# A change to a kernel

A Trainium2 kernel in Tile for eight cores. Each change is traced through the code before it is run; then its result is given, and at the end why.

## The inputs

From the reference program:

~~~python
D_MODEL = 1024
BATCH = 1
SEQ = 1024
DEPTH = 1
DEC_BATCH = 1
DEC_SEQ = 256
PAST_LEN = 128
GRID_W = 64
N_HEADS = 8
HEAD_DIM = 64
ATTN_WIDTH = N_HEADS * HEAD_DIM
CONV_WIDTH = D_MODEL - ATTN_WIDTH
WIN_H_MAX = 8
WIN_W = 16
Q_COL_BLOCK = 16
K_COL_BLOCK = Q_COL_BLOCK + WIN_W
D_FF = 2816
PROJ_WIDTH = 3 * ATTN_WIDTH + 3 * CONV_WIDTH + 2 * D_MODEL
DEEPNORM_ALPHA = (2 * DEPTH) ** 0.25
DEEPNORM_BETA = (8 * DEPTH) ** -0.25
LN_EPS = 1e-5
kernel_name = 'hybrid_natten_shortconv_deepnorm_encoder'
_first_inputs = setup_float32
_narrow_inputs = setup_float32
~~~

The reference program's inputs, by name, type and shape, before any split over the cores:

~~~text
x_prompt: bfloat16 [1, 1024, 1024]
x_sample: bfloat16 [1, 256, 1024]
w_in: bfloat16 [1, 1024, 5120]
b_in: bfloat16 [1, 5120]
attn_rpb: bfloat16 [1, 8, 15, 31]
sc_conv_w: bfloat16 [1, 3, 512]
sc_conv_b: bfloat16 [1, 512]
w_br_attn: bfloat16 [1, 512, 1024]
w_br_conv: bfloat16 [1, 512, 1024]
w_o: bfloat16 [1, 1024, 1024]
b_o: bfloat16 [1, 1024]
ln1_g: bfloat16 [1, 1024]
ln1_b: bfloat16 [1, 1024]
ffn_w_up: bfloat16 [1, 1024, 5632]
ffn_b_up: bfloat16 [1, 5632]
ffn_conv_w: bfloat16 [1, 3, 5632]
ffn_conv_b: bfloat16 [1, 5632]
ffn_w_down: bfloat16 [1, 2816, 1024]
ffn_b_down: bfloat16 [1, 1024]
ln2_g: bfloat16 [1, 1024]
ln2_b: bfloat16 [1, 1024]
~~~

## The kernel

This version passes the check below. Lines that stand in the diff are not repeated here, as marked.

~~~python
import numpy as np
import concourse.bass as bass
from concourse import mybir
from concourse.masks import make_identity
BF = mybir.dt.bfloat16
F32 = mybir.dt.float32
OP = mybir.AluOpType
ACT = mybir.ActivationFunctionType
ALPHA = 2.0 ** 0.25
EPS = 1e-5
AXES = ("core_a", "core_b", "hbm")
NEG = -1e30
def input_shard_spec():
    return {
        "x_prompt": (None, AXES, None),
        "x_sample": (None, AXES, None),
        "attn_rpb": (None, AXES, None, None),
        "sc_conv_w": (None, None, AXES),
        "sc_conv_b": (None, AXES),
    }
def kernel(tc, ins, outs):
    nc = tc.nc
    pid = nc.partition_id()
    D = 1024
    KD = 8
    FF = 2816
    HT = 164
    xp = ins["x_prompt"][0]
    xs = ins["x_sample"][0]
    w_in = ins["w_in"][0]
    b_in = ins["b_in"][0]
    w_up = ins["ffn_w_up"][0]
    w_dn = ins["ffn_w_down"][0]
    qj = np.arange(64)
    js = np.clip(qj - 8, 0, 48)
    valid = (qj[None, :] >= js[:, None]) & (qj[None, :] < js[:, None] + 16)
    mask_np = np.where(valid, 0.0, NEG).astype(np.float32)
    mask_c = nc.inline_tensor(np.concatenate([mask_np, mask_np], 0), "attn_mask")
    pp = np.arange(128)
    tok_c = nc.inline_tensor(np.concatenate(
        [np.where(pp[:, None] % t == pp[None, :] % t, t / 128.0, 0.0) for t in (64, 32)], 1).astype(np.float32),
        "token_mean")
    edge_np = np.ones((8, 4), np.float32)
    edge_np[0, 0] = edge_np[0, 2] = 0.0
    edge_np[7, 1] = edge_np[7, 3] = 0.0
    edge_c = nc.inline_tensor(edge_np, "edge_mask")
    rpb_pad = nc.dram_tensor("rpb_pad", [64, 15, 128], BF)
    from contextlib import ExitStack
    with ExitStack() as es:
        es.enter_context(tc.manual_schedule())
        P1 = es.enter_context(tc.sbuf_pool(name="p1", bufs=1))
        PE = es.enter_context(tc.sbuf_pool(name="pe", bufs=1))
        PW = es.enter_context(tc.sbuf_pool(name="pw", bufs=11))
        PR = es.enter_context(tc.sbuf_pool(name="pr", bufs=2))
        PH = es.enter_context(tc.sbuf_pool(name="ph", bufs=3))
        PS = es.enter_context(tc.psum_pool(name="ps", bufs=5))
        PT = es.enter_context(tc.psum_pool(name="pt", bufs=3))
        cursor = {"early": 0, "late": 0}
        def shared(when, shape, dt, name):
            size = int(np.prod(shape[1:])) * (4 if dt == F32 else 2)
            off = cursor[when]
            cursor[when] = off + (size + 127) // 128 * 128
            return PE.tile(shape, dt, name=name, offset=off)
        def mm_bank():
            return PS.tile([128, 512], F32, name="mmb")
        def tr_bank(shape, dt):
            return PT.tile(shape, dt, name="trb")
        ident = P1.tile([128, 128], BF, name="ident")
        make_identity(nc, ident[:])
        ones = P1.tile([128, 128], BF, name="ones")
        nc.vector.memset(ones[:], 1.0 / D)
        half = P1.tile([128, 1], F32, name="half")
        nc.vector.memset(half[:], -0.5)
        ones_f = P1.tile([128, 1], F32, name="ones_f")
        nc.vector.memset(ones_f[:], 1.0)
        q = nc.gpsimd
        def wslot(shape):
            return PW.tile(shape, BF, name="wslot")
        xpn = shared("early", [128, D], BF, "xpn")
        xsn = shared("early", [32, D], BF, "xsn")
        nc.sync.dma_start(out=xpn[:], in_=xp)
        nc.sync.dma_start(out=xsn[:], in_=xs)
        rp = shared("early", [15, 128], BF, "rp")
        nc.vector.memset(rp[:], 0.0)
        rows = [shared("early", [128, 128], BF, f"rows{i}") for i in range(4)]
        for r in rows[::-1]:
            nc.vector.memset(r[:], 0.0)
        rA = shared("early", [128, 10, KD, 64], BF, "rA")
        rB = shared("early", [128, 10, KD, 64], BF, "rB")
        rS = shared("early", [128, 10, KD, 32], BF, "rS")
# ... lines 91 to 104 stand in the diff
        rowload(rows[0], 88, 16, b_in[3072:5120])
        rowload(rows[0], 104, 8, ins["b_o"][0])
        rowload(rows[0], 112, 8, ins["ln1_g"][0])
        rowload(rows[0], 120, 8, ins["ln1_b"][0])
        rowload(rows[0], 0, 44, ins["ffn_b_up"][0])
        rowload(rows[0], 44, 44, cw[0])
        rowload(rows[1], 0, 44, cw[1])
# ... lines 112 to 119 stand in the diff
        xo = P1.tile([128, KD, HT], BF, name="xo")
# ... lines 121 to 129 stand in the diff
            nc.vector.tensor_copy(sxA[:], tb[:, :, 0:64])
            nc.vector.tensor_copy(sxB[:], tb[:, :, 64:128])
            tbs = tr_bank([128, KD, 32], BF)
            for k in range(KD):
                nc.tensor.transpose(tbs[:, k, :], xsn[:, k * 128:(k + 1) * 128], ident[0:32, 0:32])
            nc.vector.tensor_copy(sxS[:], tbs[:])
            incs = [cc.remote_dma_broadcast_einops(d, s_[:], remote_sem=sem, repeat="R p k t -> S p R k t")
# ... lines 137 to 144 stand in the diff
        nc.vector.tensor_copy(xo[:, :, 131:163], sxS[:])
        Tn = shared("early", [128, 8, 64], BF, "Tn")
        Ts = shared("early", [128, 16, 64], BF, "Ts")
# ... lines 148 to 167 stand in the diff
        wbc = ins["w_br_conv"][0].rearrange("(r p) c -> p r c", p=64)
        for s in range(2):
            w = wslot([128, 8, 512])
            nc.sync.dma_start(out=w[0:64], in_=wba[:, :, s * 512:(s + 1) * 512])
            nc.sync.dma_start(out=w[64:128], in_=wbc[:, :, s * 512:(s + 1) * 512])
            wbr.append(w)
        wo = []
        w_o_k = ins["w_o"][0].rearrange("(k p) c -> p k c", p=128)
        for s in range(2):
            w = wslot([128, KD, 512])
            nc.sync.dma_start(out=w[:], in_=w_o_k[:, :, s * 512:(s + 1) * 512])
            wo.append(w)
        wu = []
        w_up_k = w_up.rearrange("(k p) c -> p k c", p=128)
        for s in range(11):
            w = wslot([128, KD, 512])
            nc.sync.dma_start(out=w[:, :, 0:256], in_=w_up_k[:, :, s * 256:(s + 1) * 256])
            nc.sync.dma_start(out=w[:, :, 256:512], in_=w_up_k[:, :, FF + s * 256:FF + (s + 1) * 256])
            wu.append(w)
        wd = []
        w_dn_k = w_dn.rearrange("(k p) c -> p k c", p=128)
        for s in range(6):
            n = 4 if s < 5 else 2
            w = wslot([128, 4, D])
            nc.sync.dma_start(out=w[:, 0:n, :], in_=w_dn_k[:, 4 * s:4 * s + n, :])
            wd.append(w)
        cols = P1.tile([128, 512], F32, name="cols")
        def columns(i):
            tb = tr_bank([128, 128], BF)
            nc.tensor.transpose(tb[:], rows[i][:], ident[:])
# ... lines 198 to 211 stand in the diff
        za = shared("early", [128, 1284], BF, "za")
        for c0 in (0, 1025, 1026, 1283):
            nc.gpsimd.memset(z[64:128, c0:c0 + 1], 0.0)
        def part(ap, c):
            if c == 2:
                return ap[:, 1024:1280].rearrange("p (r t) -> p r t", t=32)
            return ap[:, 0:1024].rearrange("p (r h t) -> p r h t", h=2, t=64)[:, :, c, :]
        for c in range(3):
            src = (rA, rB, rS)[c]
            n = 512 if c < 2 else 256
# ... lines 222 to 237 stand in the diff
            if c == 1:
                nc.vector.tensor_copy(xo[:, :, 0:1], rB[:, bass.ds(pv, 1), :, 63:64].rearrange("p r k t -> p (r k) t"))
            if c == 2:
# ... lines 241 to 258 stand in the diff
        cc = a2a.enter_context(tc.collective(replica_groups=[list(range(8))], shared_outs=[recv[:]], sems=1))
        nc.gpsimd.memset(send[:, 0, 0:1], 0.0)
        nc.gpsimd.memset(send[:, 7, 129:130], 0.0)
        nc.gpsimd.memset(send[:, 0, 130:131], 0.0)
        nc.gpsimd.memset(send[:, 7, 163:164], 0.0)
        cs = lambda i: cols[64:128, c_sc + i:c_sc + i + 1]
        zb, ze = z[64:128], za[64:128, 1:1283]
        gp_ = nc.gpsimd
        gp_.tensor_scalar(ze, zb[:, 1:1283], cs(1), cs(3), OP.mult, OP.add)
        zt = shared("early", [128, 1284], BF, "zt")[64:128, 1:1283]
        for tap in (0, 2):
            gp_.tensor_scalar(zt, zb[:, tap:tap + 1282], cs(tap), None, OP.mult)
            gp_.tensor_tensor(ze, ze, zt, OP.add)
        gp_.tensor_tensor(send[64:128, :, 1:129], za[64:128, 1:1025].rearrange("p (s t) -> p s t", t=128),
                          gbT[:, 0:1024].rearrange("p (s t) -> p s t", t=128), OP.mult)
        gp_.tensor_tensor(send[64:128, :, 131:163], za[64:128, 1027:1283].rearrange("p (s t) -> p s t", t=32),
                          gbT[:, 1024:1280].rearrange("p (s t) -> p s t", t=32), OP.mult)
        def halos(eng, p0):
            s = send[p0:p0 + 64]
            eng.tensor_copy(s[:, 0:7, 129:130], s[:, 1:8, 1:2])
            eng.tensor_copy(s[:, 1:8, 0:1], s[:, 0:7, 128:129])
            eng.tensor_copy(s[:, 0:7, 163:164], s[:, 1:8, 131:132])
            eng.tensor_copy(s[:, 1:8, 130:131], s[:, 0:7, 162:163])
        halos(gp_, 64)
        st = P1.tile([128, 40], F32, name="st")
        for i in (0, 1, 2):
            columns(i)
        gh = P1.tile([128, 16], F32, name="gh")
        nc.vector.tensor_scalar(gh[:], cols[:, c_bg:c_bg + 16], 0.5, None, OP.mult)
        tg = P1.tile([128, 16, HT], F32, name="tg")
        gates = iter(range(16))
        def gate():
            m = next(gates, None)
            if m is None:
                return
            pb = mm_bank()
            w = wg[m // 4]
            for k in range(KD):
# ... lines 297 to 302 stand in the diff
            i0, i1, prompt = blocks[n]
            nk = 512 if prompt else 256
            win = [min(max(i - 4, 0), 8) if prompt else 0 for i in (i0, i1)]
            tb0 = 0 if prompt else 1024
            bases = [w - i + 7 for w, i in zip(win, (i0, i1))]
            if bases[0] == bases[1]:
                assert bases[0] == 3
                table = Tn[:, 0:nk // 64, :]
            else:
                table = Ts[:, bases[0]:bases[0] + nk // 64, :]
            sb = mm_bank()
            for h, i in enumerate((i0, i1)):
                k0 = tb0 + 64 * win[h]
                nc.tensor.matmul(sb[64 * h:64 * h + 64, 0:nk], lhsT=qT[:, tb0 + 64 * i:tb0 + 64 * i + 64],
                                 rhs=kT[:, k0:k0 + nk], start=True, stop=True)
            s1 = PR.tile([128, 512], F32, name="s1")
            nm = st[:, 4 * n:4 * n + 1]
            nc.vector.tensor_tensor_reduce(s1[:, 0:nk], sb[:, 0:nk], table.rearrange("p a b -> p (a b)"),
                                           -1.0, 3e38, OP.add, OP.min, nm)
            pr = PR.tile([128, 512], BF, name="pr")
            sm = st[:, 4 * n + 1:4 * n + 2]
            nc.scalar.activation(pr[:, 0:nk], s1[:, 0:nk], ACT.Exp, bias=nm, scale=-1.0, accum_out=sm)
            state[n] = (win, nk, pr, sm)
        def normed(n):
            win, nk, pr, sm = state[n]
            rs = st[:, 4 * n + 2:4 * n + 3]
            nc.vector.reciprocal(rs, sm)
            pn = PR.tile([128, 512], BF, name="pn")
            nc.vector.tensor_scalar(pn[:, 0:nk], pr[:, 0:nk], rs, None, OP.mult)
            state[n] = (win, nk, pn)
        def turned(n):
            win, nk, pn = state[n]
            tb = tr_bank([128, 4, 128], BF)
            nch = nk // 128
            for c in range(nch):
                nc.tensor.transpose(tb[:, c, :], pn[:, c * 128:(c + 1) * 128], ident[:])
            pT = PR.tile([128, 4, 128], BF, name="pT")
            nc.vector.tensor_copy(pT[:, 0:nch, :], tb[:, 0:nch, :])
            state[n] = (win, nch, pT)
        def values(n):
            win, nch, pT = state.pop(n)
            i0, i1, prompt = blocks[n]
            yb = tr_bank([64, 128], F32)
            for h in range(2):
                for c in range(nch):
                    if not prompt:
                        vi = 15 + c
                    elif win[h] % 2 == 0:
                        vi = win[h] // 2 + c
                    else:
                        vi = 8 + (win[h] - 1) // 2 + c
                    nc.tensor.matmul(yb[:, 64 * h:64 * h + 64], lhsT=Vn[:, vi, :],
                                     rhs=pT[:, c, 64 * h:64 * h + 64], start=c == 0, stop=c == nch - 1)
            if prompt:
                nc.scalar.copy(send[0:64, i0 // 2, 1:129], yb[:])
            else:
# ... lines 359 to 377 stand in the diff
        cc.wait_inc(rsem, inc, acquire=[recv[:]])
# ... lines 379 to 387 stand in the diff
            pc = mm_bank()
            w = wbr[m // 4]
            ms = slice((m % 4) * 128, (m % 4) * 128 + 128)
            for r in range(8):
                nc.tensor.matmul(pa[:, 0:HT], lhsT=w[0:64, r, ms], rhs=recv[0:64, r, :], start=r == 0, stop=r == 7)
                nc.tensor.matmul(pc[:, 0:HT], lhsT=w[64:128, r, ms], rhs=recv[64:128, r, :], start=r == 0, stop=r == 7)
            m1 = PR.tile([128, HT], F32, name="m1")
            m2 = PR.tile([128, HT], F32, name="m2")
# ... lines 396 to 433 stand in the diff
        pq = tr_bank([128, 512], F32)
        nc.scalar.activation(dummy[:, 1:2], tg[:, 15, 0:1], ACT.Square)
        nc.scalar.activation(dummy[:, 2:3], dummy[:, 1:2], ACT.Sqrt)
        def mixed(pb, m):
            nc.vector.scalar_tensor_tensor(y[:, m, :], pb[:, 0:HT], 0.5, xa[:, m, :], OP.mult, OP.add)
            nc.scalar.activation(ysq[:, m, :], y[:, m, :], ACT.Square)
        def stats(k):
            nc.tensor.matmul(pm[:, 0:HT], lhsT=ones[:], rhs=y[:, k, :], start=k == 0, stop=k == KD - 1)
            nc.tensor.matmul(pq[:, 0:HT], lhsT=ones[:], rhs=ysq[:, k, :], start=k == 0, stop=k == KD - 1)
        pbs = [mm_bank() for _ in range(4)]
        for k in range(KD):
            for m in range(4):
                nc.tensor.matmul(pbs[m][:, 0:HT], lhsT=wo[0][:, k, m * 128:m * 128 + 128],
                                 rhs=mT[:, k, :], start=k == 0, stop=k == KD - 1)
        for m in range(4):
            mixed(pbs[m], m)
        for m in range(4, 8):
            pb = mm_bank()
            for k in range(KD):
                nc.tensor.matmul(pb[:, 0:HT], lhsT=wo[1][:, k, (m % 4) * 128:(m % 4) * 128 + 128],
                                 rhs=mT[:, k, :], start=k == 0, stop=k == KD - 1)
            mixed(pb, m)
            if m >= 5:
                for k in range(2 * (m - 5), 2 * (m - 4)):
                    stats(k)
        stats(6)
        stats(7)
        msq = shared("late", [128, HT], F32, "msq")
        var = shared("late", [128, HT], F32, "var")
        rstd = shared("late", [128, HT], BF, "rstd")
        nmr = shared("late", [128, HT], BF, "nmr")
        nc.scalar.activation(msq[:], pm[:, 0:HT], ACT.Square)
        nc.vector.scalar_tensor_tensor(var[:], pq[:, 0:HT], EPS, msq[:], OP.add, OP.subtract)
        nc.vector.tensor_scalar(var[:], var[:], EPS, None, OP.max)
# ... lines 468 to 482 stand in the diff
            w, mi = wu[m // 2], m % 2
            for gv in range(2):
                for k in range(KD) if outer is None else [outer]:
                    nc.tensor.matmul(banks[gv], lhsT=w[:, k, gv * 256 + mi * 128:gv * 256 + mi * 128 + 128],
                                     rhs=x1[:, k, :], start=k == 0, stop=k == KD - 1)
        def taps(m, banks):
            u1 = PH.tile([128, 2, 162], BF, name="u1")
            for gv in range(2):
                c = m + 22 * gv
                nc.scalar.activation(u1[:, gv, :], banks[gv][:, 1:163], ACT.Identity,
                                     bias=cbias[:, 2, c:c + 1], scale=col(c_w1 + c))
            e = ed[:, m:m + 23:22, :]
            for c0, st_, e0 in ((0, 130, 0), (127, 34, 1)):
                sl = u1[:, :, c0:c0 + st_ + 1:st_]
                gp_.tensor_tensor(sl, sl, e[:, :, e0:4:2], OP.subtract)
            live[m] = (banks, u1)
        def other_taps(m):
            banks, u1 = live[m]
            ac = PR.tile([128, 2, 162], BF, name="ac")
            h = PH.tile([128, 2, 162], BF, name="hh")
            for gv in range(2):
                c = m + 22 * gv
                nc.vector.scalar_tensor_tensor(ac[:, gv, :], banks[gv][:, 0:162], col(c_w0 + c), u1[:, gv, :],
                                               OP.mult, OP.add)
                nc.vector.scalar_tensor_tensor(h[:, gv, :], banks[gv][:, 2:164], col(c_w2 + c), ac[:, gv, :],
                                               OP.mult, OP.add)
            live[m] = h
        def glu(m):
            h = live.pop(m)
            gl = PR.tile([128, 162], BF, name="gl")
            nc.scalar.activation(gl[:], h[:, 0, :], ACT.Gelu_apprx_tanh)
            gp_.tensor_tensor(hT[:, m, :], gl[:], h[:, 1, :], OP.mult)
        first = [[mm_bank()[:, 0:HT] for _ in range(2)] for _ in range(2)]
        for k in range(KD):
            for m in range(2):
                up(m, first[m], k)
        for m in range(22 + 2):
            if m < 22:
                if m < 2:
                    banks = first[m]
                else:
                    b = mm_bank()
                    banks = [b[:, 0:HT], b[:, 256:256 + HT]]
                    up(m, banks)
                taps(m, banks)
            if 1 <= m < 23:
                other_taps(m - 1)
            if m >= 2:
                glu(m - 2)
            if 4 <= m < 4 + KD:
                for k in (m - 4,):
                    gp_.tensor_scalar(xa1[:, k, :], y[:, k, :], ag[:, k:k + 1], ag[:, 8 + k:9 + k], OP.mult, OP.add)
        o0 = outs[0][0].rearrange("(r b t) c -> t r b c", b=2, t=64)
        o1 = outs[1][0].rearrange("(r t) c -> t r c", t=32)
        groups = [(0, 64, 512, 0), (64, 64, 512, 0), (130, 32, 256, 1)]
        accs = []
        for t0, tk, n, v in groups:
            acc = tr_bank([128, n], F32)
            per = n // 128
            for k in range(KD):
                j = k // per
                nc.tensor.matmul(acc[tk * j:tk * j + tk, (k % per) * 128:(k % per) * 128 + 128],
                                 lhsT=xa1[:, k, t0 + 1:t0 + 1 + tk], rhs=ident[:],
                                 start=k % per == 0, stop=False, tile_position=(0, tk * j))
            accs.append(acc)
        outp = [wslot([128, 8, n]) for _, _, n, _ in groups]
        mvs = []
        def down(gi, ks):
            t0, tk, n, v = groups[gi]
            for k in ks:
                for j in range(D // n):
# ... lines 554 to 559 stand in the diff
            nc.vector.bn_stats(bs[:], accs[gi][:])
# ... lines 561 to 596 stand in the diff
            for j in range(D // n):
                cs_ = slice(j * n, j * n + n)
                dst = o1[:, :, cs_] if v else o0[:, :, gi, cs_]
                (nc.sync if j % 2 else nc.scalar).dma_start(out=dst, in_=outp[gi][tk * j:tk * j + tk])
~~~

## The check

Each version is built for the chip and then run in the instruction-level simulator with its race detector on. The run must end, and the outputs must be finite and agree with the reference within bounds. A version can fail by a data race, a semaphore race, a deadlock, NaN or inf, wrong values, a read of memory that it has not written, or a refusal by the build. The simulator fills memory that was never written with NaN and refuses most reads of bytes that still belong to an earlier tile. Tile gives a tile its slot at its first write; tiles of one tag take their slots in the order in which the code first writes them, while other ready work may be reordered; a deadlock over slots is found when the kernel is built.

## Change 1, to the kernel above

~~~diff
--- before.py
+++ after.py
@@ -91,14 +91,15 @@
         nc.vector.memset(rA[:, 9], 0.0)
         nc.vector.memset(rB[:, 0], 0.0)
         nc.vector.memset(rS[:, 0:10:9], 0.0)
-        wq = shared("early", [128, KD, 384], BF, "wq")
+        wq = shared("early", [128, KD, 6, 64], BF, "wq")
         w_in_k = w_in.rearrange("(k p) c -> p k c", p=128)
-        order = [0, 5, 1, 3, 2, 4]
-        for n, g in enumerate(order):
-            nc.sync.dma_start(out=wq[:, :, n * 64:(n + 1) * 64],
-                              in_=w_in_k[:, :, bass.ds(pid * 64 + g * 512, 64)])
+        w_in_h = w_in[:, 0:3072].rearrange("(k p) (g c) -> p k g c", p=128, g=6)
+        for k in range(0, KD, 4):
+            for kk in range(k, k + 4):
+                nc.sync.dma_start(out=wq[:, kk], in_=w_in_h[:, kk, :, bass.ds(pid * 64, 64)])
         nc.scalar.dma_start(out=rp[:, 48:79], in_=ins["attn_rpb"][0, 0])
-        nc.scalar.dma_start(out=rpb_pad[:, :, :].rearrange("q d c -> d q c"), in_=rp[:].unsqueeze(1).to_broadcast([15, 64, 128]))
+        dummy = P1.tile([128, 4], F32, name="dummy")
+        nc.scalar.activation(dummy[:, 0:1], half[:], ACT.Exp)
         cw = ins["ffn_conv_w"][0]
         def rowload(tile, r0, n, src):
             nc.scalar.dma_start(out=tile[r0:r0 + n, :], in_=src.rearrange("(n c) -> n c", c=128))
@@ -112,8 +113,6 @@
         rowload(rows[1], 44, 44, cw[2])
         rowload(rows[2], 0, 44, ins["ffn_conv_b"][0])
         rowload(rows[2], 44, 8, ins["ffn_b_down"][0])
-        dummy = P1.tile([128, 4], F32, name="dummy")
-        nc.scalar.activation(dummy[:, 0:1], half[:], ACT.Exp)
         sxA = P1.tile([128, KD, 64], BF, name="sxA")
         sxB = P1.tile([128, KD, 64], BF, name="sxB")
         sxS = P1.tile([128, KD, 32], BF, name="sxS")
@@ -121,9 +120,11 @@
         maskt = shared("early", [128, 64], F32, "maskt")
         pieces = [(rA[:, 1:9], sxA), (rB[:, 1:9], sxB), (rS[:, 1:9], sxS)]
         with tc.collective(replica_groups=[list(range(8))], shared_outs=[p_[0] for p_ in pieces], sems=3) as cc:
-            for n, g in enumerate(order):
-                q.dma_start(out=rows[3][n // 2:n // 2 + 1, (n % 2) * 64:(n % 2) * 64 + 64],
-                            in_=b_in[bass.ds(pid * 64 + g * 512, 64)].unsqueeze(0))
+            for h in range(2):
+                q.dma_start(out=rows[3][0:6, 64 * h:64 * h + 64],
+                            in_=b_in[0:3072].rearrange("(g c) -> g c", g=6)[:, bass.ds(pid * 64, 64)])
+            q.dma_start(out=rows[3][6:9, 64:128], in_=ins["sc_conv_w"][0])
+            q.dma_start(out=rows[3][9:10, 64:128], in_=ins["sc_conv_b"][:, :])
             tb = tr_bank([128, KD, 128], BF)
             for k in range(KD):
                 nc.tensor.transpose(tb[:, k, :], xpn[:, k * 128:(k + 1) * 128], ident[:])
@@ -137,8 +138,6 @@
                     for (d, s_), sem in zip(pieces, cc.sems)]
             for (d, s_), sem, inc in zip(pieces, cc.sems, incs):
                 cc.wait_inc(sem, inc, acquire=[d])
-        q.dma_start(out=rows[3][3:6, 64:128], in_=ins["sc_conv_w"][0])
-        q.dma_start(out=rows[3][6:7, 64:128], in_=ins["sc_conv_b"][:, :])
         q.dma_start(out=maskt[:], in_=mask_c[:, :])
         nc.vector.tensor_copy(xo[:, :, 1:65], sxA[:])
         nc.vector.tensor_copy(xo[:, :, 65:129], sxB[:])
@@ -148,20 +147,24 @@
         nc.vector.memset(Ts[:], 0.0)
         def skew(d0, n):
             return bass.AP(rpb_pad, 63 + d0 * 128, [[1919, 64], [128, n], [1, 64]])
+        def after_arrival(dma):
+            tc.add_manual_dep(dma.ins, arrived.ins.name, mybir.DependencyInfo(
+                mybir.DependencyClass.Sync, mybir.DependencyReason.DATA), reason="the all-gather goes first")
+        pv = nc.vector.partition_id()
+        arrived = nc.vector.tensor_copy(
+            xo[:, :, 129:130], rA[:, bass.ds(pv + 2, 1), :, 0:1].rearrange("p r k t -> p (r k) t"))
+        dma = q.dma_start(out=rpb_pad[:, :, :].rearrange("q d c -> d q c"), in_=rp[:].unsqueeze(1).to_broadcast([15, 64, 128]))
+        after_arrival(dma)
         q.dma_start(out=Tn[0:64], in_=skew(3, 8))
         q.dma_start(out=Tn[64:128], in_=skew(3, 8))
         q.dma_start(out=Ts[0:64, 0:15, :], in_=skew(0, 15))
         q.dma_start(out=Ts[64:128, 1:16, :], in_=skew(0, 15))
-        pv = nc.vector.partition_id()
-        arrived = nc.vector.tensor_copy(
-            xo[:, :, 129:130], rA[:, bass.ds(pv + 2, 1), :, 0:1].rearrange("p r k t -> p (r k) t"))
         wg = []
         for s in range(4):
             w = wslot([128, KD, 512])
             dma = nc.sync.dma_start(out=w[:], in_=w_in_k[:, :, 3072 + s * 512:3072 + (s + 1) * 512])
             if s == 0:
-                tc.add_manual_dep(dma.ins, arrived.ins.name, mybir.DependencyInfo(
-                    mybir.DependencyClass.Sync, mybir.DependencyReason.DATA), reason="the all-gather goes first")
+                after_arrival(dma)
             wg.append(w)
         wbr = []
         wba = ins["w_br_attn"][0].rearrange("(r p) c -> p r c", p=64)
@@ -198,14 +201,16 @@
             nc.vector.tensor_copy(cols[:, i * 128:(i + 1) * 128], tb[:])
         columns(3)
         c_bup, c_w0, c_bg, c_bo, c_g1, c_b1 = 0, 44, 88, 104, 112, 120
-        c_w1, c_w2, c_qkv, c_sc = 128, 172, 384, 387
+        c_w1, c_w2, c_qkv, c_sc = 128, 172, 384, 390
         c_cb, c_bd = 256, 300
         def col(c):
             return cols[:, c:c + 1]
-        qsc = P1.tile([128, 2], F32, name="qsc")
-        nc.vector.memset(qsc[0:64, 0:1], 0.125)
-        nc.vector.memset(qsc[64:128, 0:1], 1.0)
-        nc.vector.tensor_tensor(qsc[:, 1:2], col(c_qkv), qsc[:, 0:1], OP.mult)
+        qb = P1.tile([128, 4], F32, name="qb")
+        nc.vector.memset(qb[0:64, 3:4], 0.125)
+        nc.vector.memset(qb[64:128, 3:4], 1.0)
+        nc.vector.tensor_scalar(qb[0:64, 0:1], cols[0:64, c_qkv:c_qkv + 1], 0.125, None, OP.mult)
+        nc.vector.tensor_copy(qb[0:64, 1:3], cols[0:64, c_qkv + 1:c_qkv + 3])
+        nc.vector.tensor_copy(qb[64:128, 0:3], cols[64:128, c_qkv + 3:c_qkv + 6])
         NT = 1280
         qkv = [shared("early", [128, NT], BF, f"qkv{i}") for i in range(3)]
         z = shared("early", [128, 1284], BF, "z")
@@ -222,16 +227,16 @@
             for i in range(3):
                 pb = mm_bank()
                 for k in range(KD):
-                    nc.tensor.matmul(pb[:, 0:n], lhsT=wq[:, k, i * 128:(i + 1) * 128],
+                    nc.tensor.matmul(pb[:, 0:n], lhsT=wq[:, k, i:i + 4:3, :],
                                      rhs=src[:, 1:9, k, :], start=k == 0, stop=k == KD - 1)
                 dst = part(qkv[i], c)
                 sp = pb[:, 0:n].rearrange("p (r t) -> p r t", r=8)
                 if i == 0:
-                    nc.scalar.activation(dst, sp, ACT.Identity, bias=qsc[:, 1:2], scale=qsc[:, 0:1])
+                    nc.scalar.activation(dst, sp, ACT.Identity, bias=qb[:, 0:1], scale=qb[:, 3:4])
                 elif i == 1:
-                    nc.vector.tensor_scalar(dst, sp, col(c_qkv + 1), None, OP.add)
+                    nc.vector.tensor_scalar(dst, sp, qb[:, 1:2], None, OP.add)
                 else:
-                    nc.scalar.activation(dst, sp, ACT.Identity, bias=col(c_qkv + 2))
+                    nc.scalar.activation(dst, sp, ACT.Identity, bias=qb[:, 2:3])
             if c == 0:
                 nc.vector.tensor_tensor(Tn[:], Tn[:], maskt[:].unsqueeze(1).to_broadcast([128, 8, 64]), OP.add)
                 nc.vector.tensor_tensor(Ts[:], Ts[:], maskt[:].unsqueeze(1).to_broadcast([128, 16, 64]), OP.add)
@@ -241,18 +246,10 @@
                 nc.vector.tensor_copy(xo[:, :, 130:131], rS[:, bass.ds(pv, 1), :, 31:32].rearrange("p r k t -> p (r k) t"))
                 nc.vector.tensor_copy(xo[:, :, 163:164], rS[:, bass.ds(pv + 2, 1), :, 0:1].rearrange("p r k t -> p (r k) t"))
             if c == 1:
-                nc.vector.tensor_tensor(z[64:128, 1:1025], qkv[0][64:128, 0:1024], qkv[1][64:128, 0:1024], OP.mult)
-        nc.vector.tensor_tensor(z[64:128, 1027:1283], qkv[0][64:128, 1024:1280], qkv[1][64:128, 1024:1280], OP.mult)
+                nc.vector.tensor_tensor(z[64:128, 1:1025], qkv[0][64:128, 0:1024], qkv[2][64:128, 0:1024], OP.mult)
+        nc.vector.tensor_tensor(z[64:128, 1027:1283], qkv[0][64:128, 1024:1280], qkv[2][64:128, 1024:1280], OP.mult)
         qT, kT, vT = (t[0:64] for t in qkv)
-        gbT = qkv[2][64:128]
-        Vn = shared("early", [128, 17, 64], BF, "Vn")
-        groups = [(0, [128 * j for j in range(8)]), (8, [128 * j + 64 for j in range(7)]),
-                  (15, [1024, 1152])]
-        for base, offs in groups:
-            tb = tr_bank([128, 8, 64], BF)
-            for j, o in enumerate(offs):
-                nc.tensor.transpose(tb[:, j, :], vT[:, o:o + 128], ident[0:64, 0:64])
-            nc.vector.tensor_copy(Vn[:, base:base + len(offs), :], tb[:, 0:len(offs), :])
+        gbT = qkv[1][64:128]
         send = P1.tile([128, 8, HT], BF, name="send")
         recv = P1.tile([128, 8, HT], BF, name="recv")
         a2a = ExitStack()
@@ -297,6 +294,49 @@
                 nc.tensor.matmul(pb[:, 0:HT], lhsT=w[:, k, (m % 4) * 128:(m % 4) * 128 + 128],
                                  rhs=xo[:, k, :], start=k == 0, stop=k == KD - 1)
             nc.scalar.activation(tg[:, m, :], pb[:, 0:HT], ACT.Tanh, bias=gh[:, m:m + 1], scale=0.5)
+        Vn = shared("early", [128, 17, 64], BF, "Vn")
+        groups = [(0, [128 * j for j in range(8)]), (8, [128 * j + 64 for j in range(7)]),
+                  (15, [1024, 1152])]
+        def v_group(base, offs):
+            tb = tr_bank([128, 8, 64], BF)
+            for j, o in enumerate(offs):
+                nc.tensor.transpose(tb[:, j, :], vT[:, o:o + 128], ident[0:64, 0:64])
+            nc.vector.tensor_copy(Vn[:, base:base + len(offs), :], tb[:, 0:len(offs), :])
+        xa = P1.tile([128, KD, HT], F32, name="xa")
+        for k in range(KD):
+            nc.gpsimd.tensor_scalar(xa[:, k, :], xo[:, k, :], ALPHA, col(c_bo + k), OP.mult, OP.add)
+        edge = P1.tile([128, 4], F32, name="edge")
+        q.dma_start(out=edge[:], in_=edge_c[bass.ds(pid, 1), :].to_broadcast([128, 4]))
+        tok = P1.tile([128, 256], F32, name="tok")
+        q.dma_start(out=tok[:], in_=tok_c[:, :])
+        g2 = [P1.tile([128, n], BF, name=f"g2{n}") for n in (512, 256)]
+        b2 = [P1.tile([128, n], BF, name=f"b2{n}") for n in (512, 256)]
+        for ts, src in ((g2, ins["ln2_g"][:, :]), (b2, ins["ln2_b"][:, :])):
+            for t, n in zip(ts, (512, 256)):
+                tk = n // 8
+                for j in range(D // n):
+                    q.dma_start(out=t[tk * j:tk * j + tk, :], in_=src[:, n * j:n * j + n].to_broadcast([tk, n]))
+        bup = cols[:, c_bup:c_bup + 44]
+        w0 = cols[:, c_w0:c_w0 + 44]
+        w2 = cols[:, c_w2:c_w2 + 44]
+        cbias = P1.tile([128, 3, 44], F32, name="cbias")
+        ed = P1.tile([128, 44, 4], F32, name="ed")
+        ag = P1.tile([128, 16], F32, name="ag")
+        em = P1.tile([128, 4], F32, name="em")
+        def conv_constants():
+            gp_.tensor_tensor(cbias[:, 0, :], bup, w0, OP.mult)
+            gp_.tensor_tensor(cbias[:, 1, :], bup, w2, OP.mult)
+            gp_.tensor_tensor(cbias[:, 2, :], bup, cols[:, c_w1:c_w1 + 44], OP.mult)
+            gp_.tensor_tensor(cbias[:, 2, :], cbias[:, 2, :], cols[:, c_cb:c_cb + 44], OP.add)
+            for i in range(2):
+                gp_.tensor_tensor(cbias[:, 2, :], cbias[:, 2, :], cbias[:, i, :], OP.add)
+            gp_.tensor_scalar(em[:], edge[:], -1.0, 1.0, OP.mult, OP.add)
+            for i, side in ((0, 0), (1, 1), (2, 0), (3, 1)):
+                gp_.tensor_scalar(ed[:, :, i], cbias[:, side, :], em[:, i:i + 1], None, OP.mult)
+            gp_.tensor_scalar(ag[:, 0:8], cols[:, c_g1:c_g1 + 8], ALPHA, None, OP.mult)
+            gp_.tensor_scalar(ag[:, 8:16], cols[:, c_b1:c_b1 + 8], ALPHA, None, OP.mult)
+            gp_.tensor_tensor(ag[:, 8:16], ag[:, 8:16], cols[:, c_bd:c_bd + 8], OP.add)
+        conv_constants()
         blocks = [(r, r + 1, True) for r in range(0, 16, 2)] + [(r, r + 1, False) for r in range(0, 4, 2)]
         state = {}
         def scores(n):
@@ -359,19 +399,19 @@
                 s0 = 4 * (i0 // 2)
                 nc.scalar.copy(send[0:64, s0:s0 + 4, 131:163], yb[:].rearrange("p (s t) -> p s t", t=32))
         nb = len(blocks)
-        for i in range(nb + 2):
+        for i in range(nb + 3):
             if i < nb:
                 scores(i)
             if 1 <= i <= nb:
                 normed(i - 1)
-            if i >= 1 and i < nb + 1:
+            if i < 3:
+                v_group(*groups[i])
+            if i >= 1:
                 gate()
-            if 1 <= i <= nb:
-                turned(i - 1)
-            if 3 <= i < 7:
-                gate()
-            if i >= 2:
-                values(i - 2)
+            if 2 <= i < nb + 2:
+                turned(i - 2)
+            if i >= 3:
+                values(i - 3)
         halos(nc.vector, 0)
         (rsem,) = cc.sems
         inc = cc.remote_dma_broadcast_einops(recv[:], send[:], remote_sem=rsem, rearrange="R p S t -> S p R t")
@@ -379,9 +419,6 @@
         a2a.close()
         for _ in range(16):
             gate()
-        xa = P1.tile([128, KD, HT], F32, name="xa")
-        for k in range(KD):
-            nc.gpsimd.tensor_scalar(xa[:, k, :], xo[:, k, :], ALPHA, col(c_bo + k), OP.mult, OP.add)
         mT = shared("late", [128, KD, HT], BF, "mT")
         for m in range(8):
             pa = mm_bank()
@@ -396,38 +433,6 @@
             nc.vector.scalar_tensor_tensor(m1[:], tg[:, m, :], 1.0, pa[:, 0:HT], OP.add, OP.mult)
             nc.vector.scalar_tensor_tensor(m2[:], tg[:, 8 + m, :], 1.0, pc[:, 0:HT], OP.add, OP.mult)
             nc.gpsimd.tensor_tensor(mT[:, m, :], m1[:], m2[:], OP.add)
-        edge = P1.tile([128, 4], F32, name="edge")
-        q.dma_start(out=edge[:], in_=edge_c[bass.ds(pid, 1), :].to_broadcast([128, 4]))
-        tok = P1.tile([128, 256], F32, name="tok")
-        q.dma_start(out=tok[:], in_=tok_c[:, :])
-        g2 = [P1.tile([128, n], BF, name=f"g2{n}") for n in (512, 256)]
-        b2 = [P1.tile([128, n], BF, name=f"b2{n}") for n in (512, 256)]
-        for ts, src in ((g2, ins["ln2_g"][:, :]), (b2, ins["ln2_b"][:, :])):
-            for t, n in zip(ts, (512, 256)):
-                tk = n // 8
-                for j in range(D // n):
-                    q.dma_start(out=t[tk * j:tk * j + tk, :], in_=src[:, n * j:n * j + n].to_broadcast([tk, n]))
-        bup = cols[:, c_bup:c_bup + 44]
-        w0 = cols[:, c_w0:c_w0 + 44]
-        w2 = cols[:, c_w2:c_w2 + 44]
-        cbias = P1.tile([128, 3, 44], F32, name="cbias")
-        ed = P1.tile([128, 44, 4], F32, name="ed")
-        ag = P1.tile([128, 16], F32, name="ag")
-        em = P1.tile([128, 4], F32, name="em")
-        def conv_constants():
-            gp_.tensor_tensor(cbias[:, 0, :], bup, w0, OP.mult)
-            gp_.tensor_tensor(cbias[:, 1, :], bup, w2, OP.mult)
-            gp_.tensor_tensor(cbias[:, 2, :], bup, cols[:, c_w1:c_w1 + 44], OP.mult)
-            gp_.tensor_tensor(cbias[:, 2, :], cbias[:, 2, :], cols[:, c_cb:c_cb + 44], OP.add)
-            for i in range(2):
-                gp_.tensor_tensor(cbias[:, 2, :], cbias[:, 2, :], cbias[:, i, :], OP.add)
-            gp_.tensor_scalar(em[:], edge[:], -1.0, 1.0, OP.mult, OP.add)
-            for i, side in ((0, 0), (1, 1), (2, 0), (3, 1)):
-                gp_.tensor_scalar(ed[:, :, i], cbias[:, side, :], em[:, i:i + 1], None, OP.mult)
-            gp_.tensor_scalar(ag[:, 0:8], cols[:, c_g1:c_g1 + 8], ALPHA, None, OP.mult)
-            gp_.tensor_scalar(ag[:, 8:16], cols[:, c_b1:c_b1 + 8], ALPHA, None, OP.mult)
-            gp_.tensor_tensor(ag[:, 8:16], ag[:, 8:16], cols[:, c_bd:c_bd + 8], OP.add)
-        conv_constants()
         y = shared("late", [128, KD, HT], BF, "y")
         ysq = shared("late", [128, KD, HT], BF, "ysq")
         pm = tr_bank([128, 512], F32)
@@ -468,15 +473,18 @@
         nc.vector.reciprocal(var[:], var[:])
         nc.scalar.activation(rstd[:], var[:], ACT.Sqrt)
         nc.vector.tensor_tensor(nmr[:], pm[:, 0:HT], rstd[:], OP.mult)
-        nc.scalar.activation(dummy[:, 3:4], var[:, 0:1], ACT.Gelu_apprx_tanh)
         x1 = shared("late", [128, KD, HT], BF, "x1")
         xa1 = shared("late", [128, KD, HT], BF, "xa1")
         for k in range(KD):
             nc.vector.tensor_tensor(y[:, k, :], y[:, k, :], rstd[:], OP.mult)
             nc.vector.tensor_tensor(y[:, k, :], y[:, k, :], nmr[:], OP.subtract)
-            nc.scalar.activation(x1[:, k, :], y[:, k, :], ACT.Identity, bias=col(c_b1 + k), scale=col(c_g1 + k))
+            if k in (2, 5):
+                nc.vector.tensor_scalar(x1[:, k, :], y[:, k, :], col(c_g1 + k), col(c_b1 + k), OP.mult, OP.add)
+            else:
+                nc.scalar.activation(x1[:, k, :], y[:, k, :], ACT.Identity, bias=col(c_b1 + k), scale=col(c_g1 + k))
             gp_.tensor_tensor(x1[:, k, 129:131], x1[:, k, 129:131], edge[:, 1:3], OP.mult)
             gp_.tensor_tensor(x1[:, k, 0:164:163], x1[:, k, 0:164:163], edge[:, 0:4:3], OP.mult)
+        nc.scalar.activation(dummy[:, 3:4], var[:, 0:1], ACT.Gelu_apprx_tanh)
         hT = shared("late", [128, 22, 162], BF, "hT")
         live = {}
         def up(m, banks, outer=None):
@@ -554,6 +562,9 @@
                     nc.tensor.matmul(accs[gi][tk * j:tk * j + tk, :], lhsT=hT[:, k, t0:t0 + tk],
                                      rhs=wd[k // 4][:, k % 4, j * n:(j + 1) * n],
                                      start=False, stop=k == 21, tile_position=(0, tk * j))
+        epsm = P1.tile([128, 2], F32, name="epsm")
+        gp_.memset(epsm[:, 0:1], 0.0)
+        gp_.memset(epsm[:, 1:2], EPS)
         def moments(gi):
             bs = PH.tile([128, 6], F32, name="bs")
             mv = PH.tile([128, 2], F32, name="mv")
@@ -561,36 +572,39 @@
             nc.vector.bn_aggr(mv[:], bs[:])
             nc.vector.scalar_tensor_tensor(mv[:, 1:2], mv[:, 0:1], mv[:, 0:1], mv[:, 1:2], OP.mult, OP.add)
             mvs.append(mv)
-        def finish(gi):
+        def pooled(gi):
             t0, tk, n, v = groups[gi]
             sq = PH.tile([128, 8], F32, name="sq")
             pst = mm_bank()
-            nc.tensor.matmul(pst[:, 0:2], lhsT=tok[:, 128 * v:128 * v + 128], rhs=mvs[gi][:], start=True, stop=True)
+            w = tok[:, 128 * v:128 * v + 128]
+            nc.tensor.matmul(pst[:, 0:2], lhsT=w, rhs=epsm[:], start=True, stop=False)
+            nc.tensor.matmul(pst[:, 0:2], lhsT=w, rhs=mvs[gi][:], start=False, stop=True)
             nc.vector.tensor_copy(sq[:, 0:2], pst[:, 0:2])
             nc.vector.scalar_tensor_tensor(sq[:, 2:3], sq[:, 0:1], sq[:, 0:1], sq[:, 1:2], OP.mult, OP.subtract)
-            nc.vector.tensor_scalar(sq[:, 2:3], sq[:, 2:3], -1.0, 0.0, OP.mult, OP.max)
-            nc.vector.tensor_scalar(sq[:, 3:4], sq[:, 2:3], EPS, None, OP.add)
+            nc.vector.tensor_scalar(sq[:, 3:4], sq[:, 2:3], -1.0, EPS, OP.mult, OP.max)
             gp_.tensor_tensor(sq[:, 4:5], sq[:, 3:4], half[:], OP.pow)
-            nc.vector.scalar_tensor_tensor(sq[:, 5:6], sq[:, 0:1], -1.0, sq[:, 4:5], OP.mult, OP.mult)
-            t1 = PR.tile([128, n], BF, name=f"ln{n}")
-            nc.scalar.activation(t1[:], accs[gi][:], ACT.Identity, bias=sq[:, 5:6], scale=sq[:, 4:5])
-            nc.vector.tensor_tensor(t1[:], t1[:], g2[v][:], OP.mult)
+            return sq
+        def finish(gi, sq):
+            t0, tk, n, v = groups[gi]
+            t1 = PR.tile([128, n], F32, name=f"ln{n}")
+            nc.vector.scalar_tensor_tensor(t1[:], accs[gi][:], sq[:, 0:1], g2[v][:], OP.subtract, OP.mult)
             o = PR.tile([128, n], BF, name=f"o{n}")
-            nc.vector.tensor_tensor(o[:], t1[:], b2[v][:], OP.add)
+            nc.vector.scalar_tensor_tensor(o[:], t1[:], sq[:, 4:5], b2[v][:], OP.mult, OP.add)
             return cc.remote_dma_broadcast_einops(outp[gi][:], o[:], remote_sem=cc.sems[gi], repeat="R p c -> S p R c")
         with tc.collective(replica_groups=[list(range(8))], shared_outs=[g_[:] for g_ in outp], sems=3) as cc:
             incs = []
             down(0, range(22))
             moments(0)
-            down(1, range(11))
-            incs.append(finish(0))
-            down(1, range(11, 22))
+            down(1, range(6))
+            incs.append(finish(0, pooled(0)))
+            down(1, range(6, 22))
             moments(1)
-            down(2, range(11))
-            incs.append(finish(1))
-            down(2, range(11, 22))
+            down(2, range(10))
+            sq = pooled(1)
+            down(2, range(10, 22))
+            incs.append(finish(1, sq))
             moments(2)
-            incs.append(finish(2))
+            incs.append(finish(2, pooled(2)))
             for g_, sem, inc in zip(outp, cc.sems, incs):
                 cc.wait_inc(sem, inc, acquire=[g_[:]])
         for gi, (t0, tk, n, v) in enumerate(groups):
~~~

### Trace

1. Hunks in order.
- `wq` becomes [128, 8, 6, 64], loaded by eight per-`kk` DMAs. The `rpb_pad` write leaves the scalar queue, and `dummy`/Exp moves up.
- `rows[3]` is refilled in rows 0:6, 6:9 and 9:10, inside the first collective.
- `arrived` moves up. The `rpb_pad` write goes on `q` behind `after_arrival`.
- `c_sc` becomes 390; `qsc` becomes `qb` [128, 4].
- The projection takes `wq[:, k, i:i + 4:3, :]` with new biases. `z` and `gbT` take other tiles, and the `Vn` build leaves its place.
- `v_group`, `xa`, `edge`, `tok`, `g2`, `b2` and `conv_constants` now stand before attention.
- The attention loop is one stage longer (tags pn, pT, trb).
- `x1` for k 2 and 5 moves to VectorE. The Gelu dummy moves after that loop.
- `epsm` is new, `finish` is split into `pooled` and `finish`, and `ln{n}` becomes F32.

2. Do the groups still pair correctly? The old order [0,5,1,3,2,4] gave tiles (0,5), (1,3), (2,4), so z = 5·3 and the gate factor was 4. The slices 0:4:3, 1:5:3 and 2:6:3 give (0,3), (1,4), (2,5). The new z is `qkv[0]`·`qkv[2]` = 3·5, and `gbT = qkv[1][64:128]` is 4. Groups 0, 1, 2 stay in partitions 0:64 for q, k, v. The lhsT holds 2·64 = 128 columns, partition in dim 0 and later dims as element steps. The Trainium skill's SBUF page allows that operand form. `w_in_h[:, kk, :, ds(pid*64, 64)]` is [128, 6, 64], as is `wq[:, kk]`, and pid*64+64 is at most 512. All eight kk are written.

3. Do the biases follow? `columns(3)` puts row g of `rows[3]` in column 384+g. Both halves of rows 0:6 carry b_in of group g. `qb[0:64, 0:1]` is 0.125·b0 and `qb[0:64, 1:3]` is b1, b2. `qb[64:128, 0:3]` comes from columns 387:390, which are b3, b4, b5. Column 3 is the scale, 0.125 below and 1.0 above, so q is 0.125x+0.125b. The conv weights in rows 6:9 land at 390..392 and the conv bias at 393, which is `cs(0)`..`cs(3)` with `c_sc` 390. Every column of `qb` is written over all 128 partitions before use, so this closes.

4. Can `after_arrival` on `q` make a cycle? The Pool order is: first collective with its waits, `maskt`, then the `rpb_pad` DMA waiting for `arrived` on VectorE. Before `arrived`, VectorE has the `xo` copies and the memset of Ts, none of which needs `rpb_pad` or the Tn DMAs. `arrived` needs the gathered `rA`, whose wait stands earlier in the program. VectorE first needs the Tn data at c == 0, after `arrived`. No cycle.

5. Is the `rpb_pad` write ordered before the `skew` reads, now on one queue? The Trainium skill's DMA page says the same queue does not order two such DMAs; a semaphore wait is needed. No explicit wait is printed. Tile tracks RAW by tile access history and emits a wait unless the engine has observed the required tick. `skew` names the same handle, `bass.AP(rpb_pad, ...)`, and issuing a DMA does not observe its completion. The dependence is Tile's to order, with a small remainder on how it treats a DRAM handle on one queue.

6. Is `Vn` complete before `values`? The trips run: i=0 scores(0), v_group 0; i=1 scores(1), normed(0), v_group 1, gate; i=2 scores(2), normed(1), v_group 2, gate, turned(0); i=3 turned(1), values(0). Bases 0 (8), 8 (7) and 15 (2) fill all 17 entries by i=2. With nb = 10, the last trip i=12 does gate and values(9); turned(9) was at i=11. `groups` is rebound only after this loop.

7. Do the two-slot tags hold? normed(n+1) precedes turned(n) in one trip, so two pn are live. normed(n+2) is a trip later, after turned(n)'s transposes on TensorE. turned(n+1) precedes values(n), so two pT are live; turned(n+2) comes after values(n). For pr, scores(n+2) follows normed(n). The trb order is vg0, vg1, vg2, t0, t1, y0, t2, y1, ... over three slots. t0 needs the copy of vg0 at i=0, y0 needs the copy of vg2 at i=2, and y1 needs the t1 copy at i=3, all issued earlier. The engine orders close no loop. Twelve gates run in the loop and the last four after it, through the `next(gates, None)` guard.

8. Are the moved Pool reads supplied? `xa` reads all 164 columns of `xo`: 0, 1:65, 65:129, 129, 130, 131:163 and 163 are written by the c loop's end. `col(c_bo + k)` and all constants of `conv_constants` come from `columns(0..2)`, which stand earlier. `edge` is loaded before `em` uses it. None of these needs the later exchange, so the remote send is delayed, not blocked.

9. Is the new normalization right? In `tok` each column holds 128/t entries of t/128, sum 1, so the `epsm` matmul adds EPS to the second moment. The second matmul has `start=False` in the same private bank; the `down` groups are in PT banks, so no other `start` clears it. `sq[:, 2:3]` is mean² − (E2+EPS), and times −1 with max EPS it is var+EPS. `finish` forms (acc−mean)·g2, then ·rstd+b2. It has one PSUM input, as the Trainium skill's PSUM page requires of VectorE. `epsm` is memset fully. The cuts 6/16 and 10/12 cover 22 each.

10. Does SBUF still fit? `ln512` and `ln256` in F32 add 2·(1024+512) = 3072 B.
- P1 with 32-byte padding: 34592.
- PE, early side: 58368 (late: 22912).
- PW: 11·8192 = 90112.
- PR: 2·12096 = 24192.
- PH: 3·1440 = 4320.

The sum is 211584 B. The Trainium skill's SBUF page gives about 208 KiB usable. It fits by about 1,200 B under 32-byte padding; a further unseen reservation could matter.

11. The remaining places. For k 2 and 5 `x1` is y·g1+b1 with the same per-partition columns, as in the activation. The Gelu dummy reads `var`, long written. The Exp dummy reads `half`, memset earlier.

12. Weighing: no certain fault was found. The riskiest new access is the `rpb_pad` read after a write on the same queue, closed by Tile's tracking of the handle named in `skew`. Next is the SBUF margin of about 1,200 B. The forecast is that the version passes.

Verdict before the run: it passes the check (chance of passing: 83 in 100).

### Result

The version was refused by the build.

~~~text
AssertionError: matmul: the stationary operand (lhsT) lowers to [[3072, 128], [192, 2], [1, 64]], which must be a [K, M] pattern with exactly one free dimension (got 3 dims including the partition dim); slice or rearrange lhsT so its free dims merge (the compiler back end: "RHS AP can only have one free dimension")
~~~

## Trying a fix

The build accepts one free dimension in a stationary operand. The refused pattern is `wq[:, k, i:i + 4:3, :]`: a `wq` partition row holds 8·6·64 = 3072 elements, groups i and i+3 lie 3·64 = 192 apart, and each gives 64 contiguous elements. As 192 is not 64, [192, 2] and [1, 64] cannot merge. The `lhsT` line of the change sets this off, over the new group order 0 to 5 in `wq`. A repair can put the pairs (0,3), (1,4), (2,5) side by side, as 128 columns each. Doing so in the load keeps one 128-column matmul per i; splitting the matmul would double their number. Each `kk` then takes two loads, one for each half of the groups, each with three dimensions. No other printed `lhsT` has two free dimensions.

~~~diff
--- before.py
+++ after.py
@@ -92,10 +92,12 @@
         nc.vector.memset(rB[:, 0], 0.0)
         nc.vector.memset(rS[:, 0:10:9], 0.0)
-        wq = shared("early", [128, KD, 6, 64], BF, "wq")
+        wq = shared("early", [128, KD, 384], BF, "wq")
         w_in_k = w_in.rearrange("(k p) c -> p k c", p=128)
         w_in_h = w_in[:, 0:3072].rearrange("(k p) (g c) -> p k g c", p=128, g=6)
         for k in range(0, KD, 4):
             for kk in range(k, k + 4):
-                nc.sync.dma_start(out=wq[:, kk], in_=w_in_h[:, kk, :, bass.ds(pid * 64, 64)])
+                for h in range(2):
+                    nc.sync.dma_start(out=wq[:, kk, :].rearrange("p (i h c) -> p i h c", h=2, c=64)[:, :, h, :],
+                                      in_=w_in_h[:, kk, 3 * h:3 * h + 3, bass.ds(pid * 64, 64)])
         nc.scalar.dma_start(out=rp[:, 48:79], in_=ins["attn_rpb"][0, 0])
         dummy = P1.tile([128, 4], F32, name="dummy")
@@ -228,5 +230,5 @@
                 pb = mm_bank()
                 for k in range(KD):
-                    nc.tensor.matmul(pb[:, 0:n], lhsT=wq[:, k, i:i + 4:3, :],
+                    nc.tensor.matmul(pb[:, 0:n], lhsT=wq[:, k, i * 128:(i + 1) * 128],
                                      rhs=src[:, 1:9, k, :], start=k == 0, stop=k == KD - 1)
                 dst = part(qkv[i], c)
~~~

The stationary operand is again 128 contiguous columns, with group i in the first 64 and i+3 in the last, so `qb`, `z` and `gbT` keep their meaning. Sixteen loads write all 8·384 columns once, and the space is unchanged. The new risk is small: the strided destination view. The larger risk is a fault that the refusal hid, in the `rpb_pad` write, the SBUF margin of about 1,200 bytes or the longer attention loop. Chance of passing: 82 in 100.

The patched version passed the check.

The run confirms that the patched version builds and passes the simulator check; it was not run on a chip. The patch cures the fault for the check: `lhsT` really becomes one run of 128 columns. It gives up the single load per `kk`, so sixteen loads stand where the change had eight, and keeps the rest of the change. The printed code shows no other stationary operand to mend. No run tested any other hunk alone.

## Why change 1 failed

The deciding rule is the one in the build's message: outside DoubleRow, a stationary operand has one partition dimension and one free dimension. Two free dimensions, each of more than one element, count as one only where the outer step equals the inner step times its count. The SBUF page of the Trainium skill describes the general operand form; the build's rule for `lhsT` is narrower. Before the change, `wq[:, k, i * 128:(i + 1) * 128]` met it, because the load order had already put each pair side by side.

On a chip. The build refuses this version, so no program exists and nothing reaches a chip.

The trace in hindsight. Step 2 went wrong. It visited the faulty line and computed "2·64 = 128 columns, partition in dim 0 and later dims as element steps", then passed it on the SBUF page's general operand form. The column count was checked, but not whether the columns form one free dimension. `rhs=src[:, 1:9, k, :]` also has two free dimensions and stands unchanged in the patched version, but it is the moving operand, so it says nothing about `lhsT`.

Step 4 is also false where it puts "first collective with its waits" in Pool order. `cc.wait_inc` executes nothing by default; later accesses of the acquired `rA`, `rB` and `rS` wait. Its finding of no cycle stands.

Step 12's forecast that the version passes was false. The two risks that it named were the `rpb_pad` read after a write and the margin of about 1,200 B. The patch does not touch the `rpb_pad` lines, and `wq` keeps 3072 elements in a row, so the patched version passes with both.

To carry over. When a change turns a matmul's lhsT into a stepped slice of a higher-dimensional tile, write out its [step, count] pairs. Outside DoubleRow, the free dimensions must merge into one, so among those of more than one element each outer step must equal the inner step times its count.
